# Input stage of a layer: key projection moved between the pool products, with new weight-tile order, weight slots, block numbers and waits on PE, ACT and DVE

A Trainium2 kernel in raw Bass, reviewed for correctness before it was run.

## The reference

~~~python
import jax, jax.numpy as jnp
from jax import lax
import numpy as np
D_MODEL = 1024
BATCH = 1
SEQ = 512
DEPTH = 2
F32 = jnp.float32
CTX_LEN = 256
GRID_W = 64
BRANCH_WIDTH = D_MODEL // 2
N_BRANCH = 3
POOL_GROUPS = 4
POOL_WINDOWS = (2, 4, 8, 16)
POOL_WIDTH = BRANCH_WIDTH
POOL_GDIM = POOL_WIDTH // POOL_GROUPS
M_HEADS = 4
M_HDIM = BRANCH_WIDTH // M_HEADS
M_WIDTH = M_HEADS * M_HDIM
M_CHUNK = 128
A_HDIM = 64
A_Q_HEADS = BRANCH_WIDTH // A_HDIM
A_KV_HEADS = A_Q_HEADS // 4
A_GROUP = A_Q_HEADS // A_KV_HEADS
A_Q_WIDTH = A_Q_HEADS * A_HDIM
A_KV_WIDTH = A_KV_HEADS * A_HDIM
WINDOW = 128
A_BLOCK = 128
ROPE_BASE = 10000.0
ROPE_PAIRS = A_HDIM // 4
D_FF = ((8 * D_MODEL + 3 * 256 - 1) // (3 * 256)) * 256
SPLIT_SIZES = (POOL_WIDTH, M_WIDTH, M_WIDTH, M_WIDTH, M_WIDTH, 2 * M_HEADS, 2 * M_HEADS,
               A_Q_WIDTH, A_KV_WIDTH, A_KV_WIDTH, N_BRANCH * D_MODEL)
IN_WIDTH = sum(SPLIT_SIZES)
DN_ALPHA = (2 * DEPTH) ** 0.25
DN_BETA = (8 * DEPTH) ** -0.25
LN_EPS = 1e-5
kernel_name = 'hybrid_pool_mlstm_swa_dit_trunk'
def _layer_norm(x, g=None, b=None):
    xf = x.astype(F32)
    mu = jnp.mean(xf, -1, keepdims=True)
    var = jnp.mean(jnp.square(xf - mu), -1, keepdims=True)
    y = (xf - mu) * lax.rsqrt(var + LN_EPS)
    if g is not None:
        y = y * g.astype(F32) + b.astype(F32)
    return y.astype(x.dtype)
def _modulate(x, shift, scale):
    return _layer_norm(x) * (1.0 + scale) + shift
def _post_norm(x, y, g, b):
    return _layer_norm(DN_ALPHA * x + y, g, b)
def _swiglu(h, p):
    return (jax.nn.silu(h @ p['w_ffn_gate']) * (h @ p['w_ffn_up'])) @ p['w_ffn_down']
def _project(h, p):
    B, T, _ = h.shape
    offs = np.cumsum(SPLIT_SIZES)[:-1].tolist()
    (a, qm, km, vm, om, ig, fg, qa, ka, va, gates) = jnp.split(h @ p['w_in'], offs, axis=-1)
    def heads(t):
        return t.reshape(B, T, M_HEADS, M_HDIM).transpose(0, 2, 1, 3).astype(F32)
    m_i = (ig.reshape(B, T, 2, M_HEADS).astype(F32) + p['m_b_i']).transpose(2, 0, 3, 1)
    m_f = jax.nn.log_sigmoid(fg.reshape(B, T, 2, M_HEADS).astype(F32) + p['m_b_f']).transpose(2, 0, 3, 1)
    return {
        'pool': a,
        'm_q': heads(qm), 'm_k': heads(km) * (M_HDIM ** -0.5), 'm_v': heads(vm), 'm_o': om,
        'm_i': m_i, 'm_f': m_f,
        'a_q': qa.reshape(B, T, A_Q_HEADS, A_HDIM),
        'a_k': ka.reshape(B, T, A_KV_HEADS, A_HDIM),
        'a_v': va.reshape(B, T, A_KV_HEADS, A_HDIM),
        'gates': gates,
    }
def _pool_mixer(a, pool_w, pool_scale):
    B, T, _ = a.shape
    af = a.astype(F32)
    csum = jnp.concatenate([jnp.zeros((B, 1, POOL_WIDTH), F32), jnp.cumsum(af, axis=1)], axis=1)
    t = jnp.arange(T)
    outs = []
    for g, w in enumerate(POOL_WINDOWS):
        lo = jnp.clip(t - w // 2, 0, T)
        hi = jnp.clip(t - w // 2 + w, 0, T)
        sl = slice(g * POOL_GDIM, (g + 1) * POOL_GDIM)
        mean = (csum[:, hi, sl] - csum[:, lo, sl]) / (hi - lo).astype(F32)[None, :, None]
        outs.append(mean - af[:, :, sl])
    u = jnp.stack(outs, axis=2).astype(a.dtype)
    u = jnp.einsum('btgc,gcd->btgd', u, pool_w).reshape(B, T, POOL_WIDTH)
    return u * pool_scale
def _mlstm_chunk_step(state, xs):
    C, n, m = state
    q, k, v, ig, lf = xs
    L = q.shape[2]
    b = jnp.cumsum(lf, axis=-1)
    causal = jnp.tril(jnp.ones((L, L), bool))
    log_d = jnp.where(causal, b[..., :, None] - b[..., None, :] + ig[..., None, :], -jnp.inf)
    inter = b + m[..., None]
    m_row = jnp.maximum(inter, jnp.max(log_d, axis=-1))
    s = jnp.einsum('bhjd,bhtd->bhjt', q, k) * jnp.exp(log_d - m_row[..., None])
    w_inter = jnp.exp(inter - m_row)
    num = jnp.einsum('bhjt,bhtv->bhjv', s, v) + w_inter[..., None] * jnp.einsum('bhjd,bhdv->bhjv', q, C)
    nq = jnp.sum(s, axis=-1) + w_inter * jnp.einsum('bhjd,bhd->bhj', q, n)
    den = jnp.maximum(jnp.abs(nq), jnp.exp(-m_row))
    h = num / den[..., None]
    b_last = b[..., -1]
    g = b_last[..., None] - b + ig
    m_new = jnp.maximum(b_last + m, jnp.max(g, axis=-1))
    wk = jnp.exp(g - m_new[..., None])
    decay = jnp.exp(b_last + m - m_new)
    C_new = decay[..., None, None] * C + jnp.einsum('bht,bhtd,bhtv->bhdv', wk, k, v)
    n_new = decay[..., None] * n + jnp.einsum('bht,bhtd->bhd', wk, k)
    return (C_new, n_new, m_new), h
def _mlstm_scan(q, k, v, ig, lf, state):
    B, H, T, d = q.shape
    nc = T // M_CHUNK
    def chunks(a):
        return jnp.moveaxis(a.reshape(a.shape[:2] + (nc, M_CHUNK) + a.shape[3:]), 2, 0)
    state, h = lax.scan(_mlstm_chunk_step, state, (chunks(q), chunks(k), chunks(v), chunks(ig), chunks(lf)))
    return jnp.moveaxis(h, 0, 2).reshape(B, H, T, d), state
def _direction_inputs(pt, direction):
    parts = (pt['m_q'], pt['m_k'], pt['m_v'], pt['m_i'][direction], pt['m_f'][direction])
    if direction == 1:
        return tuple(jnp.flip(a, axis=2) for a in parts)
    return parts
def _mlstm_bidirectional(pl, pc):
    B = pl['m_q'].shape[0]
    zero = (jnp.zeros((B, M_HEADS, M_HDIM, M_HDIM), F32), jnp.zeros((B, M_HEADS, M_HDIM), F32),
            jnp.zeros((B, M_HEADS), F32))
    h_lat, h_ctx = None, None
    for direction in range(2):
        hc, state = _mlstm_scan(*_direction_inputs(pc, direction), zero)
        hl, _ = _mlstm_scan(*_direction_inputs(pl, direction), state)
        if direction == 1:
            hc, hl = jnp.flip(hc, axis=2), jnp.flip(hl, axis=2)
        h_lat = hl if h_lat is None else h_lat + hl
        h_ctx = hc if h_ctx is None else h_ctx + hc
    return h_lat, h_ctx
def _mlstm_readout(h, o, norm_w):
    B, H, T, d = h.shape
    mu = jnp.mean(h, -1, keepdims=True)
    var = jnp.mean(jnp.square(h - mu), -1, keepdims=True)
    hn = ((h - mu) * lax.rsqrt(var + LN_EPS)).transpose(0, 2, 1, 3).reshape(B, T, M_WIDTH)
    return (hn * norm_w.astype(F32) * jax.nn.sigmoid(o.astype(F32))).astype(o.dtype)
def _axial_rope_tables(n_tokens):
    rows = n_tokens // GRID_W
    row = jnp.repeat(jnp.arange(rows, dtype=F32), GRID_W)
    col = jnp.tile(jnp.arange(GRID_W, dtype=F32), rows)
    inv = ROPE_BASE ** (-jnp.arange(ROPE_PAIRS, dtype=F32) / ROPE_PAIRS)
    ang = jnp.concatenate([row[:, None] * inv, col[:, None] * inv], axis=-1)
    return jnp.cos(ang), jnp.sin(ang)
def _apply_axial_rope(x, cos, sin):
    B, T, H, d = x.shape
    xr = x.astype(F32).reshape(B, T, H, 2, 2, ROPE_PAIRS)
    x1, x2 = xr[..., 0, :], xr[..., 1, :]
    c = cos.reshape(T, 1, 2, ROPE_PAIRS)
    s = sin.reshape(T, 1, 2, ROPE_PAIRS)
    out = jnp.stack([x1 * c - x2 * s, x2 * c + x1 * s], axis=-2)
    return out.reshape(B, T, H, d).astype(x.dtype)
def _sink_attend(q, ks, vs, masks, sink):
    scale = A_HDIM ** -0.5
    logits = []
    for k, msk in zip(ks, masks):
        s = jnp.einsum('bqhgd,bkhd->bhgqk', q, k).astype(F32) * scale
        if msk is not None:
            s = jnp.where(msk, s, -jnp.inf)
        logits.append(s)
    B, Q = q.shape[:2]
    logits.append(jnp.broadcast_to(sink.astype(F32)[None, :, :, None, None], (B,) + sink.shape + (Q, 1)))
    p = jax.nn.softmax(jnp.concatenate(logits, axis=-1), axis=-1)
    out, off = None, 0
    for v, s in zip(vs, logits[:-1]):
        nk = s.shape[-1]
        o = jnp.einsum('bhgqk,bkhd->bqhgd', p[..., off:off + nk].astype(v.dtype), v)
        out = o if out is None else out + o
        off += nk
    return out
def _windowed_attention(q, k, v, kc, vc, sink):
    B, T = q.shape[:2]
    nb = T // A_BLOCK
    band = 3 * A_BLOCK
    pad = ((0, 0), (A_BLOCK, A_BLOCK), (0, 0), (0, 0))
    kp, vp = jnp.pad(k, pad), jnp.pad(v, pad)
    def block(i):
        start = i * A_BLOCK
        qb = lax.dynamic_slice_in_dim(q, start, A_BLOCK, axis=1)
        kb = lax.dynamic_slice_in_dim(kp, start, band, axis=1)
        vb = lax.dynamic_slice_in_dim(vp, start, band, axis=1)
        qpos = start + jnp.arange(A_BLOCK)
        kpos = start - A_BLOCK + jnp.arange(band)
        valid = ((jnp.abs(qpos[:, None] - kpos[None, :]) <= WINDOW)
                 & (kpos >= 0)[None, :] & (kpos < T)[None, :])
        return _sink_attend(qb, (kb, kc), (vb, vc), (valid, None), sink)
    out = lax.map(block, jnp.arange(nb))
    return jnp.moveaxis(out, 0, 1).reshape(B, T, A_Q_WIDTH)
def _merge(gates, branch_outs, p):
    B, T, _ = gates.shape
    g = jax.nn.sigmoid(gates.astype(F32)).astype(gates.dtype).reshape(B, T, N_BRANCH, D_MODEL)
    y = None
    for i, u in enumerate(branch_outs):
        yi = g[:, :, i] * (u @ p['w_branch'][i])
        y = yi if y is None else y + yi
    return y @ p['w_out']
def _trunk_layer(x, ctx, mod_x, mod_c, p, cos, sin, last):
    sh1, sc1, g1, sh2, sc2, g2 = jnp.split(mod_x, 6, axis=-1)
    csh1, csc1, cg1, csh2, csc2, cg2 = jnp.split(mod_c, 6, axis=-1)
    B, T, _ = x.shape
    px = _project(_modulate(x, sh1, sc1), p)
    pc = _project(_modulate(ctx, csh1, csc1), p)
    pool_x = _pool_mixer(px['pool'], p['pool_w'], p['pool_scale'])
    h_lat, h_ctx = _mlstm_bidirectional(px, pc)
    mlstm_x = _mlstm_readout(h_lat, px['m_o'], p['m_norm_w'])
    qx = _apply_axial_rope(px['a_q'], cos, sin).reshape(B, T, A_KV_HEADS, A_GROUP, A_HDIM)
    kx = _apply_axial_rope(px['a_k'], cos, sin)
    attn_x = _windowed_attention(qx, kx, px['a_v'], pc['a_k'], pc['a_v'], p['attn_sink'])
    mix_x = _merge(px['gates'], (pool_x, mlstm_x, attn_x), p)
    x = _post_norm(x, g1 * mix_x, p['ln1_g'], p['ln1_b'])
    x = _post_norm(x, g2 * _swiglu(_modulate(x, sh2, sc2), p), p['ln2_g'], p['ln2_b'])
    if not last:
        Bc, Lc, _ = ctx.shape
        pool_c = _pool_mixer(pc['pool'], p['pool_w'], p['pool_scale'])
        mlstm_c = _mlstm_readout(h_ctx, pc['m_o'], p['m_norm_w'])
        qc = pc['a_q'].reshape(Bc, Lc, A_KV_HEADS, A_GROUP, A_HDIM)
        attn_c = _sink_attend(qc, (pc['a_k'],), (pc['a_v'],), (None,), p['attn_sink']).reshape(Bc, Lc, A_Q_WIDTH)
        mix_c = _merge(pc['gates'], (pool_c, mlstm_c, attn_c), p)
        ctx = _post_norm(ctx, cg1 * mix_c, p['ln1_g'], p['ln1_b'])
        ctx = _post_norm(ctx, cg2 * _swiglu(_modulate(ctx, csh2, csc2), p), p['ln2_g'], p['ln2_b'])
    return x, ctx
def setup_inputs(seed: int = 0) -> dict:
    key = jax.random.key(seed)
    ks = jax.random.split(key, 24)
    L = DEPTH
    def nrm(k, shape, s):
        return jax.random.normal(k, shape, F32) * s
    return {
        'x': nrm(ks[0], (BATCH, SEQ, D_MODEL), 1.0),
        'c': nrm(ks[1], (BATCH, D_MODEL), 1.0),
        'ctx': nrm(ks[2], (BATCH, CTX_LEN, D_MODEL), 1.0),
        'c_ctx': nrm(ks[3], (D_MODEL,), 1.0),
        'w_mod': nrm(ks[4], (L, D_MODEL, 6 * D_MODEL), 0.5 * D_MODEL ** -0.5),
        'b_mod': nrm(ks[5], (L, 6 * D_MODEL), 0.01),
        'w_in': nrm(ks[6], (L, D_MODEL, IN_WIDTH), D_MODEL ** -0.5),
        'pool_w': nrm(ks[7], (L, POOL_GROUPS, POOL_GDIM, POOL_GDIM), POOL_GDIM ** -0.5),
        'pool_scale': 1.0 + nrm(ks[8], (L, POOL_WIDTH), 0.02),
        'm_b_i': nrm(ks[9], (L, 2, M_HEADS), 0.1),
        'm_b_f': jnp.linspace(3.0, 6.0, M_HEADS, dtype=F32) + nrm(ks[10], (L, 2, M_HEADS), 0.1),
        'm_norm_w': 1.0 + nrm(ks[11], (L, M_WIDTH), 0.02),
        'attn_sink': nrm(ks[12], (L, A_KV_HEADS, A_GROUP), 0.5),
        'w_branch': nrm(ks[13], (L, N_BRANCH, BRANCH_WIDTH, D_MODEL), BRANCH_WIDTH ** -0.5),
        'w_out': nrm(ks[14], (L, D_MODEL, D_MODEL), DN_BETA * D_MODEL ** -0.5),
        'ln1_g': 1.0 + nrm(ks[15], (L, D_MODEL), 0.02),
        'ln1_b': nrm(ks[16], (L, D_MODEL), 0.02),
        'ln2_g': 1.0 + nrm(ks[17], (L, D_MODEL), 0.02),
        'ln2_b': nrm(ks[18], (L, D_MODEL), 0.02),
        'w_ffn_gate': nrm(ks[19], (L, D_MODEL, D_FF), D_MODEL ** -0.5),
        'w_ffn_up': nrm(ks[20], (L, D_MODEL, D_FF), D_MODEL ** -0.5),
        'w_ffn_down': nrm(ks[21], (L, D_FF, D_MODEL), DN_BETA * D_FF ** -0.5),
    }
def reference(x, c, ctx, c_ctx, w_mod, b_mod, w_in, pool_w, pool_scale, m_b_i, m_b_f, m_norm_w,
              attn_sink, w_branch, w_out, ln1_g, ln1_b, ln2_g, ln2_b, w_ffn_gate, w_ffn_up, w_ffn_down):
    cos, sin = _axial_rope_tables(x.shape[1])
    silu_c = jax.nn.silu(c)
    silu_cc = jax.nn.silu(c_ctx)
    for l in range(DEPTH):
        p = {
            'w_in': w_in[l], 'pool_w': pool_w[l], 'pool_scale': pool_scale[l],
            'm_b_i': m_b_i[l], 'm_b_f': m_b_f[l], 'm_norm_w': m_norm_w[l], 'attn_sink': attn_sink[l],
            'w_branch': w_branch[l], 'w_out': w_out[l],
            'ln1_g': ln1_g[l], 'ln1_b': ln1_b[l], 'ln2_g': ln2_g[l], 'ln2_b': ln2_b[l],
            'w_ffn_gate': w_ffn_gate[l], 'w_ffn_up': w_ffn_up[l], 'w_ffn_down': w_ffn_down[l],
        }
        mod_x = (silu_c @ w_mod[l] + b_mod[l])[:, None, :]
        mod_c = silu_cc @ w_mod[l] + b_mod[l]
        x, ctx = _trunk_layer(x, ctx, mod_x, mod_c, p, cos, sin, l == DEPTH - 1)
    return x
_drawn_inputs = setup_inputs
def setup_inputs(seed=0):
    import zlib
    import numpy as np
    out = dict(_drawn_inputs(seed))
    spreads = {}
    factors = {'ctx': 3.78,
     'c_ctx': 3.193,
     'b_mod': 8.0,
     'pool_scale': 37.85,
     'm_b_i': 25.349,
     'm_norm_w': 60.675,
     'attn_sink': 64.0}
    for name, (base, spread) in spreads.items():
        noise = np.random.default_rng([zlib.crc32(name.encode()), seed]).standard_normal(out[name].shape)
        drawn = base * np.exp(spread * noise) if base else spread * noise
        out[name] = __import__('jax').numpy.asarray(drawn.astype(out[name].dtype))
    for name, factor in factors.items():
        out[name] = (out[name] * factor).astype(out[name].dtype)
    return out
~~~

## The kernel before

This version passed the check below.

Parts that the change does not touch are left out, as marked.

~~~python
from contextlib import ExitStack
import numpy as np
import concourse.bass as bass
from concourse import mybir
ALU = mybir.AluOpType
ACT = mybir.ActivationFunctionType
F32 = mybir.dt.float32
F32R = mybir.dt.float32r
BF16 = mybir.dt.bfloat16
AX_X = mybir.AxisListType.X
P = 128
D = 1024
SEQ = 512
CTX = 256
TOK = SEQ + CTX
DEPTH = 2
KB = D // P
NT = TOK // P
LT = SEQ // P
BW = D // 2
UB = BW // P
HEADS = 4
HD = 128
AH = 64
PAIRS = 4
FF = 2816
FB = FF // P
FG = [8, 8, 6]
MB = 6 * KB
SHIFT1, SCALE1, GATE1, SHIFT2, SCALE2, GATE2 = (KB * i for i in range(6))
ALPHA = (2 * DEPTH) ** 0.25
EPS = 1e-5
MASKED = -1e30
PAD = 8
LAT0 = PAD
CTX0 = LAT0 + SEQ + 2 * PAD
PW = CTX0 + CTX + PAD
LATW = LAT0 + SEQ + PAD
SBUF_START, SBUF_END = 16512, 229344
WINDOWS = (2, 4, 8, 16)
MODS_FIRST = 2 * KB
FIRST_RING = 8
IN_TILES = 28
LAYER_TILES = IN_TILES + 48 + KB + sum(2 * g + KB for g in FG)
BLOCKS = 9 + 2 + 4 * HEADS + 6 * KB + KB + sum(2 * g + KB for g in FG)
CONST_ALL, LATE_ALL = 16 * 4, 16 * 3
PART = 3 * KB
HALF = KB // 2
ROWS = 36
ALL = ((0, SEQ), (SEQ, CTX))
LATENT = ((0, SEQ),)
# ... lines 52 to 73 left out
def trunk(nc, x_lat, ctx, cvec, c_lines, w_mod, b_mod, w_tiles, vecs, ifbias, sinks, ln_gb, consts, tables, pool_inv, out):
    with ExitStack() as stack:
        def sem(name):
            return stack.enter_context(nc.semaphore(name))
# ... lines 78 to 208 left out
        ps = stack.enter_context(nc.psum_tensor("ps", [P, 8, 512], F32))
        spill = nc.dram_tensor("res_spill", [TOK, D], F32, kind="Internal").ap()
# ... lines 211 to 297 left out
        STATES = [(s, d) for s in range(NT - 1) for d in range(2)]
        @block.sync
        def _(sp):
# ... lines 301 to 346 left out
            for l in range(DEPTH):
                if l:
                    n = run(n, IN_TILES // 2, (KB, KB))
                    n = run(n, 3 * KB, (KB, UB))
                last = (l + 1) * LAYER_TILES - KB
                n = run(n, (last - n) // 2, (KB, KB))
                n = run(n, KB // 2, (FG[-1], FG[-1]))
        @block.gpsimd
        def _(pool):
            c = Count()
            def low_halves(tiles):
                with pool.Fori(0, tiles // 2) as i:
                    c.enter(i, {hi_done: 4, lo_done[0]: 2, lo_done[1]: 2})
                    for j in range(2):
                        for part in (slice(0, HALF), slice(HALF, KB)):
                            pool.wait_ge(hi_done, c.next(hi_done))
                            nc.gpsimd.tensor_tensor(w_lo[j][:, part, :], raw[j][:, part, :],
                                                    w_hi[j][:, part, :].bitcast(F32),
                                                    ALU.subtract).then_inc(lo_done[j], c.sig(lo_done[j]))
                    c.leave(tiles // 2)
            def gain(n_t):
                pool.wait_ge(tab_in, c.next(tab_in, 32))
# ... lines 369 to 381 left out
        def _(pe):
            c = Count()
            def cut(slot):
                pe.wait_ge(lo_done[slot], c.next(lo_done[slot]))
            def product(slot, buf, k_blocks, rhs, chunks, w0=0, fresh=True, spare=1, parts=None,
                        k_ready=None, only=None):
                begin, end = parts or (0, 3 * k_blocks)
# ... lines 389 to 427 left out
            def first_two(b, chunks, short=0):
                turned = c.now(xt_done)
                for q, (t0, size) in enumerate(chunks):
                    after = sum(n for _, n in chunks[q + 1:])
                    pe.wait_ge(h_ready, turned - 2 * (after + short) // P)
                    for j in range(2):
                        product(j, (b + j) % 2, KB, (h_hi, h_lo), chunks, spare=1 - j, only=q)
            def turn_back(par, chunks):
                pe.wait_ge(tr_free, c.now(tr_done, -1))
                for q, (t0, size) in enumerate(chunks):
                    for t in range(size // P):
                        mm = nc.tensor.transpose(ps[:, 4 + 2 * par + q, t * P:(t + 1) * P],
                                                 y_out[par][:, t0 + t * P:t0 + (t + 1) * P], ident[:])
                mm.then_inc(tr_done, c.sig(tr_done))
            pe.wait_ge(a_step, 1)
            c.next(a_step)
            for m in range(KB):
                slot = 2 * m % FIRST_RING
                modulation(first_raw[slot], first_full[slot], ps[:, 6, 2 * m:2 * m + 2])
            pe.wait_ge(const_in, CONST_ALL)
            pe.wait_ge(late_in, LATE_ALL)
            norm_turns(0)
            arrive(pe, c)
            for l in range(DEPTH):
                chunks = live(l)
                lt = tiles_of(l)
                b0 = c.now(blk_done)
                first_two(b0, chunks, TOK - lt * P)
                for g in range(2, UB):
                    product(g % 2, (b0 + g) % 2, KB, (h_hi, h_lo), chunks)
                if l:
                    pe.wait_ge(h_ready, c.now(xt_done))
                product(0, (b0 + UB) % 2, KB, (h_hi, h_lo), ALL)
                product(1, (b0 + UB + 1) % 2, KB, (h_hi, h_lo), ALL)
                for g in range(UB):
                    pe.wait_ge(pu_ready, c.next(pu_ready))
                    product(0, (b0 + UB + 2 + g) % 2, 1, (pu_hi[g % 2][:].unsqueeze(1), pu_lo[g % 2][:].unsqueeze(1)),
                            chunks, w0=g, fresh=(g == 0))
                arrive(pe, c)
                b = c.now(blk_done)
                product(1, b % 2, KB, (h_hi, h_lo), ALL)
                def rotate(z, bank):
                    nc.tensor.matmul(ps[:, bank, 0:SEQ], rot[:], z[:, 0:SEQ], start=True,
                                     stop=True).then_inc(rot_done, c.sig(rot_done))
                def queries(p, q, bank, parts=(0, PART)):
                    t0, size = chunks[q]
                    pairs = ((w_hi, h_hi), (w_hi, h_lo), (w_lo, h_hi))
                    for n in range(*parts):
                        k, (w, a) = n // 3, pairs[n % 3]
                        if q == 0 and n % (3 * HALF) == 0:
                            cut(p % 2)
                        mm = nc.tensor.matmul(ps[:, bank, 0:size], w[p % 2][:, k, :], a[:, k, t0:t0 + size],
                                              start=n == 0, stop=n == PART - 1)
                    if parts[1] == PART:
                        mm.then_inc(q_done, c.sig(q_done))
                pe.wait_ge(blk_out, c.now(blk_done, 1))
                rotate(kT, 4)
                for q in range(len(chunks)):
                    queries(0, q, 2 * ((b + 1) % 2) + q)
                pe.wait_ge(blk_out, c.now(blk_done))
                for t in range(NT):
                    mm = nc.tensor.transpose(ps[:, 6 + t // 4, (t % 4) * P:(t % 4 + 1) * P],
                                             vT[:, t * P:(t + 1) * P], ident[:])
                mm.then_inc(vt_done, c.sig(vt_done))
# ... lines 492 to 496 left out
                U = units(l)
# ... lines 498 to 500 left out
                def scores(n):
                    p, i, x = U[n]
                    rows = slice(AH * x, AH * x + AH)
                    bank = 2 + 2 * (n % 2)
                    if first + n >= 2:
                        pe.wait_ge(p_exp, first + n - 1)
                    q = qT[p % 2][rows, i * P:(i + 1) * P]
                    b = band(i)
                    if b:
                        width = len(b) * P
                        edge = [(n_, mask16[:, 0 if j < i else 1, :]) for n_, j in enumerate(b) if j != i]
                        nc.tensor.matmul(ps[:, bank, 0:width], q, kT[rows, b[0] * P:(b[-1] + 1) * P],
                                         start=True, stop=not edge)
                        for e, (n_, mask) in enumerate(edge):
                            nc.tensor.matmul(ps[:, bank, n_ * P:(n_ + 1) * P], ident16[:], mask,
                                             start=False, stop=e == len(edge) - 1)
                    nc.tensor.matmul(ps[:, bank + 1, 0:CTX], q, kT[rows, SEQ:TOK], start=True,
                                     stop=True).then_inc(s_done, c.sig(s_done))
                def turn_probs(n):
# ... lines 520 to 527 left out
                def weigh_values(n):
# ... lines 529 to 535 left out
                    mm.then_inc(pv_done, c.sig(pv_done))
                def turn_outputs(n, tiles):
                    pe.wait_ge(pv_evac, first + n)
                    for k, t in enumerate(tiles):
                        mm = nc.tensor.transpose(ps[:, 0, k * P:(k + 1) * P], att[:, t, :], ident[:])
                    mm.then_inc(at_done, c.sig(at_done))
# ... lines 542 to 577 left out
                marks = head_shares(l)
                head_chunks = (chunks, ALL, ALL, chunks)
                def head_product(j, parts=None, spare=1):
                    product(j % 2, (head_b + j) % 2, KB, (h_hi, h_lo), head_chunks[j], spare=spare, parts=parts)
                def beside(hd, place_):
                    if hd + 1 < HEADS:
# ... lines 584 to 679 left out
                def projection(k_blocks, a_hi, a_lo, k_ready=None):
# ... lines 681 to 695 left out
                    turn(1, 0)
                projection(KB, h_hi, h_lo, lambda k: pe.wait_ge(y_split, merged - KB + 1 + k))
                arrive(pe, c)
                norm_turns(l)
# ... lines 700 to 719 left out
        def _(act):
# ... lines 721 to 726 left out
            def high(slot):
                act.wait_ge(raw_full[slot], c.next(raw_full[slot], 16))
                for part in (slice(0, HALF), slice(HALF, KB)):
                    nc.scalar.activation(w_hi[slot][:, part, :], raw[slot][:, part, :], ACT.Copy).then_inc(
                        hi_done, c.sig(hi_done))
            def take(pieces, slot=None):
                act.wait_ge(blk_done, c.next(blk_done))
                if slot is not None:
# ... lines 735 to 737 left out
                ins.then_inc(blk_out, c.sig(blk_out))
            def copy_out(dst, buf, chunks, func=ACT.Copy, rows=slice(0, P), **kw):
                return [lambda q=q, t0=t0, size=size: nc.scalar.activation(
                    dst[rows, t0:t0 + size], ps[rows, 2 * buf + q, 0:size], func, **kw)
                    for q, (t0, size) in enumerate(chunks)]
            def roots(n_t):
                table(ACT.Sqrt)
                act.wait_ge(var_done, c.next(var_done))
                nc.scalar.activation(root[:, 0:n_t], aggr[:, 0:n_t, 1], ACT.Sqrt, bias=eps[:]).then_inc(
                    root_done, c.sig(root_done))
            def modulated(l, shift, scale):
                n_t = NT if shift == SHIFT1 else tiles_of(l)
                roots(n_t)
# ... lines 751 to 755 left out
                for t in range(n_t):
                    s = 0 if t < LT else 1
                    for half in range(2):
# ... lines 759 to 761 left out
                        for k in range(4):
                            kk = 4 * half + k
                            ins = nc.scalar.activation(mod32[half][:, k, :], ps[:, 4 + half, k * P:(k + 1) * P],
                                                       ACT.Identity, scale=modv[l][:, scale + kk, s:s + 1],
                                                       bias=modv[l][:, shift + kk, s:s + 1])
                        ins.then_inc(xt_act, c.sig(xt_act))
            def post_norm(n_t):
                roots(n_t)
                act.wait_ge(stat_done, c.next(stat_done))
                for t in range(n_t):
                    nc.scalar.activation(res[:, t, :], res[:, t, :], ACT.Identity, scale=rstd[:, t:t + 1],
                                         bias=nmr[:, t:t + 1]).then_inc(normed, c.sig(normed))
                c.next(x_new, n_t)
# ... lines 775 to 792 left out
            load_x(0)
            for dst, src in ((vec, vecs), (ifb, ifbias), (rot, consts[1])):
                act.dma_start(dst[:], src).then_inc(late_in, 16)
            act.wait_ge(c_in[0], 16)
# ... lines 797 to 804 left out
            for l in range(DEPTH):
                chunks = live(l)
                lt = tiles_of(l)
                width = chunks[-1][0] + chunks[-1][1]
                b0 = c.now(blk_out)
                if l:
                    act.wait_ge(stored, c.next(stored, 16 * lt))
                for g in range(2):
                    act.dma_start(inv[g][:], pool_inv[g:g + 1, :].partition_broadcast(P)).then_inc(inv_in[g], 16)
                if l:
                    act.drain().then_inc(room, 1)
                for g in range(UB):
                    if g >= 2:
                        act.wait_ge(pu_ready, c.now(pu_ready) + g - 1)
                        act.dma_start(inv[g % 2][:], pool_inv[g:g + 1, :].partition_broadcast(P)).then_inc(inv_in[g % 2], 16)
                    buf = (b0 + g) % 2
                    a = apad[g % 2]
                    pieces = [lambda buf=buf, a=a: nc.scalar.activation(a[:, LAT0:LAT0 + SEQ], ps[:, 2 * buf, 0:SEQ], ACT.Copy)]
                    if len(chunks) > 1:
                        pieces.append(lambda buf=buf, a=a: nc.scalar.activation(a[:, CTX0:CTX0 + CTX], ps[:, 2 * buf + 1, 0:CTX], ACT.Copy))
                    if g == 0:
                        act.wait_ge(py_free, c.next(py_free))
                    take(pieces, g % 2)
                c.next(pu_ready, UB)
                buf = (b0 + UB) % 2
                take([lambda q=q, t0=t0, size=size, dst=dst, r0=r0, j=j, buf=buf: nc.scalar.activation(
                    dst[:, t0:t0 + size], ps[r0:r0 + ROWS, 2 * buf + q, 0:size], ACT.Identity, bias=ifb[:, l, j:j + 1])
                    for j, (dst, r0) in enumerate(((ig, 0), (fg, 64))) for q, (t0, size) in enumerate(ALL)], 0)
                take(copy_out(kT, (b0 + UB + 1) % 2, ALL), 1)
                for g in range(UB):
                    if g >= 2:
                        act.wait_ge(py_free, c.now(py_free) + g - 1)
                    take(copy_out(pool_y[g % 2], (b0 + UB + 2 + g) % 2, chunks, scale=vec[:, l, 0, g:g + 1]),
                         0 if g == UB - 1 else None)
                c.next(py_free, UB)
                over(act, c)
                act.dma_start(cos[:], tables[0]).then_inc(tab_in, 16)
                act.dma_start(sin[:], tables[1]).then_inc(tab_in, 16)
                b = c.now(blk_out)
                take(copy_out(vT, b % 2, ALL), 1)
                def queries_out(p, q, bank):
                    t0, size = chunks[q]
                    act.wait_ge(q_done, c.next(q_done))
                    if q == len(chunks) - 1:
                        high(p % 2)
                    nc.scalar.activation(qT[p % 2][:, t0:t0 + size], ps[:, bank, 0:size], ACT.Copy).then_inc(
                        q_out, c.sig(q_out))
                for q in range(len(chunks)):
                    queries_out(0, q, 2 * ((b + 1) % 2) + q)
                U = units(l)
                first = c.now(p_exp)
                plan = beside_units(l)
                def exponentials(n):
                    p, i, x = U[n]
                    par, q4, bank = n % 2, n % 4, 2 + 2 * (n % 2)
                    nb = len(band(i))
                    act.wait_ge(s_max, first + n + 1)
                    if first + n >= 4:
                        act.wait_ge(pv_evac, first + n - 3)
                    if nb:
                        nc.scalar.activation(probs[par][:, 0:nb, :].rearrange("p a b -> p (a b)"),
                                             ps[:, bank, 0:nb * P], ACT.Exp, scale=AH ** -0.5, bias=negm[:, q4:q4 + 1])
                    head = p + PAIRS * x
                    nc.scalar.activation(esink[:, q4:q4 + 1], negm[:, q4:q4 + 1], ACT.Exp,
                                         bias=sink[:, l, head:head + 1])
                    nc.scalar.activation(probs[par][:, nb:nb + 2, :].rearrange("p a b -> p (a b)"),
                                         ps[:, bank + 1, 0:CTX], ACT.Exp, scale=AH ** -0.5,
                                         bias=negm[:, q4:q4 + 1]).then_inc(p_exp, c.sig(p_exp))
                table(ACT.Exp)
# ... lines 874 to 892 left out
                link(nc.scalar.activation(r_t[:], fg[:], ACT.Abs))
                link(nc.scalar.activation(r_a[:], r_t[:], ACT.Exp, scale=-1.0))
                nc.scalar.activation(r_b[:], r_a[:], ACT.Ln, bias=1.0).then_inc(row_act, c.sig(row_act))
                act.wait_ge(blk_done, c.next(blk_done))
# ... lines 897 to 900 left out
                nc.scalar.activation(r_w[:], r_w[:], ACT.Exp)
                nc.scalar.activation(r_e[:], r_e[:], ACT.Exp, scale=-1.0).then_inc(row_act, c.sig(row_act))
                c.next(row_dve)
                act.wait_ge(blk_done, c.next(blk_done))
# ... lines 905 to 907 left out
                def head_out(hd, j):
                    buf = (b + j) % 2
                    return (lambda: copy_out(hq[hd % 2], buf, chunks),
                            lambda: copy_out(hk[hd % 2], buf, ALL, scale=HD ** -0.5),
                            lambda: copy_out(hv, buf, ALL),
                            lambda: copy_out(ho, buf, chunks, ACT.Sigmoid))[j]()
                for j in range(2):
                    for piece in head_out(0, j):
                        ins = piece()
                    ins.then_inc(blk_out, c.sig(blk_out))
                take(head_out(0, 2), 0)
                take(head_out(0, 3), 1)
                def next_head(hd, place_):
                    if hd + 1 < HEADS:
                        for j in head_ends(l, place_):
                            if j < 3:
                                take(head_out(hd + 1, j), j % 2)
                            else:
                                act.wait_ge(blk_done, c.next(blk_done))
# ... lines 927 to 932 left out
                for hd in range(HEADS):
# ... lines 934 to 948 left out
                    def past_out(t):
# ... lines 950 to 952 left out
                        for d in range(2):
                            row = 32 * d + hd
                            ins = nc.scalar.activation(inter[t % 2][:, d, :], ps[:, 7, d * (HD + 1):(d + 1) * (HD + 1)],
                                                       ACT.Copy, scale=cols[:, t, 2, row:row + 1])
                        ins.then_inc(i_evac, c.sig(i_evac))
                    table(ACT.Exp)
# ... lines 959 to 1017 left out
                for g, blocks in enumerate(FG):
                    b = c.now(blk_out)
                    with act.Fori(0, blocks // 2) as i:
                        c.enter(i, {blk_done: 4, blk_out: 4, raw_full[0]: 32, raw_full[1]: 32, hi_done: 8, a_step: 1, pair_free: 2})
                        table(ACT.Silu)
                        for j in range(2):
                            act.wait_ge(pair_free, c.next(pair_free))
                            take(copy_out(gated[j], b % 2, chunks, ACT.Silu), 0)
                            take(copy_out(value[j], (b + 1) % 2, chunks), 1)
                        c.leave(blocks // 2)
                    last_group = l == DEPTH - 1 and g == len(FG) - 1
# ... lines 1029 to 1040 left out
        def _(dve):
# ... lines 1042 to 1064 left out
            def halves(t):
                for half in range(2):
                    dve.wait_ge(xt_act, c.next(xt_act))
                    hi = h_hi[:, 4 * half:4 * half + 4, t * P:(t + 1) * P]
                    link(v.tensor_copy(hi, mod32[half][:]))
                    v.tensor_tensor(h_lo[:, 4 * half:4 * half + 4, t * P:(t + 1) * P], mod32[half][:],
                                    hi.bitcast(F32), ALU.subtract).then_inc(h_ready, c.sig(h_ready))
            def modulated(n_t, last, first=False):
# ... lines 1073 to 1076 left out
                if first:
                    dve.wait_ge(mod_pe, KB)
                    v.tensor_tensor(modv[0][:, 0:KB, :], ps[:, 6, 0:2 * KB].rearrange("p (a b) -> p a b", b=2),
                                    bmod[:, 0, 0:KB].unsqueeze(2).broadcast_to([P, KB, 2]), ALU.add).then_inc(mod_ready, 1)
                normalised(0)
                for t in range(n_t):
# ... lines 1083 to 1096 left out
            MODULATION = {mod_full[0]: 16, mod_full[1]: 16, mod_done: 2}
# ... lines 1098 to 1116 left out
            v.tensor_scalar(negsink[:], sink[:], -1.0, None, ALU.mult)
            for first in (SCALE1, SCALE2):
                ins = v.tensor_scalar(bmod[:, :, first:first + KB], bmod[:, :, first:first + KB], 1.0, None, ALU.add)
            link(ins)
            dve.wait_ge(c_ready, 1)
            for t in range(KB):
                slot = (2 * t + 1) % FIRST_RING
                modulation(0, KB + t, t % 2, first_raw[slot], first_full[slot])
                if t < NT:
                    dve.wait_ge(x_in[t], c.next(x_in[t], 16))
                    link(sums_of(t))
            dve.wait_ge(late_in, LATE_ALL)
            modulated(NT, None, first=True)
            dve.drain().then_inc(pair_free, c.sig(pair_free, 2))
            dve.drain().then_inc(tr_free, c.sig(tr_free, 2))
            over(dve, c)
            for l in range(DEPTH):
                chunks = live(l)
                lt = tiles_of(l)
                tok = lt * P
                width = PW if len(chunks) > 1 else LATW
                segments = [(0, SEQ, LAT0), (SEQ, CTX, CTX0)][:len(chunks)]
                if l:
                    dve.wait_ge(room, 1)
                v.memset(apad[0][:], 0.0)
                v.memset(apad[1][:], 0.0).then_inc(py_free, c.sig(py_free))
                dve.wait_ge(py_free, c.now(py_free))
                products = c.now(blk_out) + UB + 2
                for g in range(UB):
                    w = WINDOWS[g]
                    a = apad[g % 2]
                    dve.wait_ge(blk_out, c.next(blk_out))
                    dve.wait_ge(inv_in[g % 2], c.next(inv_in[g % 2], 16))
                    src = a
                    for k in range(g + 1):
                        dst = sums[k % 2]
                        n = width - (2 ** (k + 1) - 1)
                        link(v.tensor_tensor(dst[:, 0:n], src[:, 0:n], src[:, 2 ** k:2 ** k + n], ALU.add))
                        src = dst
                    mean = sums[(g + 1) % 2]
                    n = width - 2 * PAD
                    link(v.tensor_tensor(mean[:, PAD:PAD + n], src[:, PAD - w // 2:PAD - w // 2 + n],
                                         inv[g % 2][:, PAD:PAD + n], ALU.mult))
                    for t0, size, at_ in segments:
                        ins = v.tensor_tensor(pool_u[:, t0:t0 + size], mean[:, at_:at_ + size], a[:, at_:at_ + size],
                                              ALU.subtract)
                    link(ins)
                    if g >= 2:
                        dve.wait_ge(blk_out, products + g - 1)
                    link(v.tensor_copy(pu_hi[g % 2][:, 0:tok], pool_u[:, 0:tok]))
                    v.tensor_tensor(pu_lo[g % 2][:, 0:tok], pool_u[:, 0:tok], pu_hi[g % 2][:, 0:tok].bitcast(F32),
                                    ALU.subtract).then_inc(pu_ready, c.sig(pu_ready))
                c.next(blk_out, 2)
                for g in range(UB):
                    dve.wait_ge(blk_out, c.next(blk_out))
                    hi = u_hi[0][:, g, 0:tok]
                    link(v.tensor_copy(hi, pool_y[g % 2][:, 0:tok]))
                    v.tensor_tensor(u_lo[0][:, g, 0:tok], pool_y[g % 2][:, 0:tok], hi.bitcast(F32),
                                    ALU.subtract).then_inc(py_free, c.sig(py_free))
                over(dve, c)
                v.memset(vaug[:, :, :, AH:AH + 1], 1.0)
                dve.wait_ge(tab_in, c.next(tab_in, 32))
                def rotated(z, bank):
                    dve.wait_ge(rot_done, c.next(rot_done))
                    v.tensor_tensor(rope_c[:], z[:, 0:SEQ], cos[:], ALU.mult)
                    link(v.tensor_tensor(rope_s[:], ps[:, bank, :], sin[:], ALU.mult))
                    v.tensor_tensor(z[:, 0:SEQ], rope_c[:], rope_s[:], ALU.add).then_inc(rope_done, c.sig(rope_done))
                rotated(kT, 4)
                dve.wait_ge(vt_done, c.next(vt_done))
                v.tensor_copy(vaug[:, 0:4, :, 0:AH], ps[:, 6, :].rearrange("p (a b d) -> p a b d", a=4, b=2))
                v.tensor_copy(vaug[:, 4:6, :, 0:AH], ps[:, 7, 0:2 * P].rearrange(
                    "p (a b d) -> p a b d", a=2, b=2)).then_inc(vt_evac, c.sig(vt_evac))
                dve.wait_ge(rope_done, c.now(rope_done))
                rotated(qT[0], 4)
                U = units(l)
                plan = beside_units(l)
                def maxima(n):
                    p, i, x = U[n]
                    q4, bank = n % 4, 2 + 2 * (n % 2)
                    head = p + PAIRS * x
                    nb = len(band(i))
                    dve.wait_ge(s_done, c.next(s_done))
# ... lines 1199 to 1207 left out
                def output(n):
# ... lines 1209 to 1213 left out
                    v.tensor_scalar(att[:, i, AH * x:AH * x + AH], ps[:, 1, 0:AH], rden[:, par:par + 1], None,
                                    ALU.mult).then_inc(pv_evac, c.sig(pv_evac))
                def outputs_split(p, tiles):
                    dve.wait_ge(at_done, c.next(at_done))
                    ts = slice(tiles[0] * P, (tiles[-1] + 1) * P)
                    turned = ps[:, 0, 0:len(tiles) * P]
                    link(v.tensor_copy(u_hi[2][:, p, ts], turned))
                    v.tensor_tensor(u_lo[2][:, p, ts], turned, u_hi[2][:, p, ts].bitcast(F32),
# ... lines 1222 to 1236 left out
                def reorder(dst, src, back=False, by=None):
                    for rows, rev in ((slice(0, 32), False), (slice(32, ROWS), True)):
                        for natural, scan in ((slice(SEQ, TOK), slice(0, CTX)), (slice(0, SEQ), slice(CTX, TOK))):
                            a_, b_ = (scan, natural) if back else (natural, scan)
                            s_ = src[rows, a_]
                            if rev:
                                s_ = s_[:, ::-1]
                            if by is None:
                                ins = v.tensor_copy(dst[rows, b_], s_)
                            else:
                                ins = v.tensor_scalar(dst[rows, b_], s_, by, None, ALU.mult)
                    return ins
                v.memset(zeros[:], 0.0)
# ... lines 1250 to 1266 left out
                ends = by_chunk(r_m)[:, :, P - 1:P]
                v.tensor_tensor(r_dec[:].unsqueeze(2), m_in[:, 0:NT].unsqueeze(2), ends, ALU.subtract)
                v.tensor_tensor(by_chunk(r_t), m_in[:, 0:NT].unsqueeze(2).broadcast_to([ROWS, NT, P]), by_chunk(r_m),
                                ALU.subtract)
                v.tensor_tensor(by_chunk(r_w), by_chunk(r_a), ends.broadcast_to([ROWS, NT, P]), ALU.subtract)
# ... lines 1272 to 1382 left out
                for k in range(KB):
                    link(v.tensor_copy(h_hi[:, k, 0:tok], y32[:, k, 0:tok])) if k else None
                    if k == 0:
                        over(dve, c)
                        link(v.tensor_copy(h_hi[:, k, 0:tok], y32[:, k, 0:tok]))
                    v.tensor_tensor(h_lo[:, k, 0:tok], y32[:, k, 0:tok], h_hi[:, k, 0:tok].bitcast(F32),
                                    ALU.subtract).then_inc(y_split, c.sig(y_split))
                def residual(alpha, m0=None, layer=1, sums=False):
# ... lines 1391 to 1449 left out
def constants():
# ... lines 1451 to 1467 left out
    tables = np.stack([np.cos(ang), np.sin(ang)]).astype(np.float32)
    inverse = np.zeros((UB, PW), np.float32)
    for g, w in enumerate(WINDOWS):
        for n, at in ((SEQ, LAT0), (CTX, CTX0)):
            tt = np.arange(n)
            count = np.clip(tt - w // 2 + w, 0, n) - np.clip(tt - w // 2, 0, n)
            inverse[g, at:at + n] = np.float32(1) / count.astype(np.float32)
    return consts, tables, inverse
def blocks_of(w):
    k, m = w.shape[0] // P, w.shape[1] // P
    return w.reshape(k, P, m, P).transpose(2, 1, 0, 3).reshape(m, P, k * P)
def modulation_tiles(w_mod):
    tiles = np.concatenate([blocks_of(w) for w in w_mod])
    rows = w_mod.transpose(0, 2, 1).reshape(tiles.shape)
    return np.concatenate([tiles[:KB], rows[KB:]])
def widened(tiles):
    if tiles.shape[-1] == KB * P:
        return tiles
    out = np.zeros(tiles.shape[:-1] + (KB * P,), tiles.dtype)
    out[..., :tiles.shape[-1]] = tiles
    return out
def layer_tiles(w_in, pool_w, w_branch, w_out, w_gate, w_up, w_down):
    sizes = (BW, BW, BW, BW, BW, 2 * HEADS, 2 * HEADS, BW, P, P, 3 * D)
    a, q, k, v, o, ig, fg, qa, ka, va, gates = np.split(w_in, np.cumsum(sizes)[:-1], axis=1)
    rows = np.zeros((D, P), w_in.dtype)
    for n, part in enumerate((ig, fg)):
        for d in range(2):
            rows[:, 64 * n + 32 * d:64 * n + 32 * d + HEADS] = part[:, HEADS * d:HEADS * (d + 1)]
    qa = qa.reshape(D, 2, PAIRS, AH).transpose(0, 2, 1, 3).reshape(D, BW)
    tiles = [blocks_of(a), blocks_of(rows), blocks_of(ka), widened(pool_w.transpose(1, 0, 2).reshape(1, P, UB * P)),
             blocks_of(va), blocks_of(qa)]
    parts = [blocks_of(z) for z in (q, k, v, o)]
    tiles += [np.stack([z[h] for z in parts]) for h in range(HEADS)]
    branch = [w_branch[0], w_branch[1],
              w_branch[2].reshape(2, PAIRS, AH, D).transpose(1, 0, 2, 3).reshape(BW, D)]
    g = blocks_of(gates).reshape(3, KB, P, KB * P)
    b = np.stack([widened(blocks_of(z)) for z in branch])
    tiles += [np.stack([g, b], axis=2).transpose(1, 0, 2, 3, 4).reshape(6 * KB, P, KB * P)]
    tiles += [blocks_of(w_out)]
    gate, up = blocks_of(w_gate), blocks_of(w_up)
    at = 0
    for n in FG:
        tiles += [np.stack([gate[at:at + n], up[at:at + n]], axis=1).reshape(2 * n, P, KB * P),
                  widened(blocks_of(w_down[at * P:(at + n) * P]))]
        at += n
    return np.concatenate(tiles)
def by_partition(z):
    z = z.reshape(z.shape[:-1] + (-1, P))
    return np.ascontiguousarray(np.moveaxis(z, -1, 0))
def kernel(x, c, ctx, c_ctx, w_mod, b_mod, w_in, pool_w, pool_scale, m_b_i, m_b_f, m_norm_w, attn_sink, w_branch,
           w_out, ln1_g, ln1_b, ln2_g, ln2_b, w_ffn_gate, w_ffn_up, w_ffn_down):
    import concourse.bacc as bacc
    from concourse.bass_utils import run_bass_kernel_spmd
    a = {n: np.asarray(z) for n, z in dict(
        x=x, c=c, ctx=ctx, c_ctx=c_ctx, w_mod=w_mod, b_mod=b_mod, w_in=w_in, pool_w=pool_w, pool_scale=pool_scale,
        m_b_i=m_b_i, m_b_f=m_b_f, m_norm_w=m_norm_w, attn_sink=attn_sink, w_branch=w_branch, w_out=w_out,
        ln1_g=ln1_g, ln1_b=ln1_b, ln2_g=ln2_g, ln2_b=ln2_b, w_ffn_gate=w_ffn_gate, w_ffn_up=w_ffn_up,
        w_ffn_down=w_ffn_down).items()}
    consts, tables, inverse = constants()
    rows = np.zeros((ROWS, DEPTH, 2), np.float32)
    for n, bias in enumerate((a["m_b_i"], a["m_b_f"])):
        for d in range(2):
            rows[32 * d:32 * d + HEADS, :, n] = bias[:, d].T
    arrays = {
        "x_lat": a["x"].reshape(SEQ, D),
        "ctx": a["ctx"].reshape(CTX, D),
        "cvec": by_partition(np.stack([a["c"].reshape(D), a["c_ctx"]])).transpose(0, 2, 1),
        "c_lines": np.stack([a["c"].reshape(D), a["c_ctx"].reshape(D)]).reshape(1, 2 * D),
        "w_mod": modulation_tiles(a["w_mod"]),
        "b_mod": by_partition(a["b_mod"]),
        "w_tiles": np.concatenate([layer_tiles(*(a[n][l] for n in (
            "w_in", "pool_w", "w_branch", "w_out", "w_ffn_gate", "w_ffn_up", "w_ffn_down"))) for l in range(DEPTH)]),
        "vecs": by_partition(np.stack([a["pool_scale"], a["m_norm_w"]], axis=1)),
        "ifbias": rows,
        "sinks": np.ascontiguousarray(np.broadcast_to(a["attn_sink"].reshape(1, DEPTH, 8), (P, DEPTH, 8))),
        "ln_gb": np.stack([a["ln1_g"], a["ln1_b"], a["ln2_g"], a["ln2_b"]], axis=1),
        "consts": consts,
# ... lines 1545 to 1549 left out
    args = {n: nc.dram_tensor(n, z.shape, mybir.dt.from_np(z.dtype), kind="ExternalInput").ap()
            for n, z in arrays.items()}
    out = nc.dram_tensor("out", (SEQ, D), F32, kind="ExternalOutput").ap()
    trunk(nc, out=out, **args)
    result = run_bass_kernel_spmd(nc, [arrays], core_ids=[0])
    return result.results[0]["out"].reshape(1, SEQ, D)
~~~

## The change

The four small pool products depend on the vector engine's split of the pooled values, and two of them reuse the `pu_hi`/`pu_lo` buffers. The change starts the first two products right after the gate rows and places the large key projection before the third, so the tensor engine has work while the later pooled values are prepared. The pool weights move to tile 5 (slot 1) and the key weights to tile 6 (slot 0). Block numbers, evacuations and `blk_out` counts are renumbered to match.

~~~diff
--- before.py
+++ after.py
@@ -457,12 +457,13 @@
                     product(g % 2, (b0 + g) % 2, KB, (h_hi, h_lo), chunks)
                 if l:
                     pe.wait_ge(h_ready, c.now(xt_done))
                 product(0, (b0 + UB) % 2, KB, (h_hi, h_lo), ALL)
-                product(1, (b0 + UB + 1) % 2, KB, (h_hi, h_lo), ALL)
                 for g in range(UB):
+                    if g == 2:
+                        product(0, (b0 + UB + 3) % 2, KB, (h_hi, h_lo), ALL)
                     pe.wait_ge(pu_ready, c.next(pu_ready))
-                    product(0, (b0 + UB + 2 + g) % 2, 1, (pu_hi[g % 2][:].unsqueeze(1), pu_lo[g % 2][:].unsqueeze(1)),
+                    product(1, (b0 + UB + 1 + g + g // 2) % 2, 1, (pu_hi[g % 2][:].unsqueeze(1), pu_lo[g % 2][:].unsqueeze(1)),
                             chunks, w0=g, fresh=(g == 0))
                 arrive(pe, c)
                 b = c.now(blk_done)
                 product(1, b % 2, KB, (h_hi, h_lo), ALL)
@@ -829,14 +830,15 @@
                 buf = (b0 + UB) % 2
                 take([lambda q=q, t0=t0, size=size, dst=dst, r0=r0, j=j, buf=buf: nc.scalar.activation(
                     dst[:, t0:t0 + size], ps[r0:r0 + ROWS, 2 * buf + q, 0:size], ACT.Identity, bias=ifb[:, l, j:j + 1])
                     for j, (dst, r0) in enumerate(((ig, 0), (fg, 64))) for q, (t0, size) in enumerate(ALL)], 0)
-                take(copy_out(kT, (b0 + UB + 1) % 2, ALL), 1)
                 for g in range(UB):
+                    if g == 2:
+                        take(copy_out(kT, (b0 + UB + 3) % 2, ALL), 0)
                     if g >= 2:
                         act.wait_ge(py_free, c.now(py_free) + g - 1)
-                    take(copy_out(pool_y[g % 2], (b0 + UB + 2 + g) % 2, chunks, scale=vec[:, l, 0, g:g + 1]),
-                         0 if g == UB - 1 else None)
+                    take(copy_out(pool_y[g % 2], (b0 + UB + 1 + g + g // 2) % 2, chunks, scale=vec[:, l, 0, g:g + 1]),
+                         1 if g == UB - 1 else None)
                 c.next(py_free, UB)
                 over(act, c)
                 act.dma_start(cos[:], tables[0]).then_inc(tab_in, 16)
                 act.dma_start(sin[:], tables[1]).then_inc(tab_in, 16)
@@ -1140,9 +1142,9 @@
                     dve.wait_ge(room, 1)
                 v.memset(apad[0][:], 0.0)
                 v.memset(apad[1][:], 0.0).then_inc(py_free, c.sig(py_free))
                 dve.wait_ge(py_free, c.now(py_free))
-                products = c.now(blk_out) + UB + 2
+                products = c.now(blk_out) + UB + 1
                 for g in range(UB):
                     w = WINDOWS[g]
                     a = apad[g % 2]
                     dve.wait_ge(blk_out, c.next(blk_out))
@@ -1165,11 +1167,11 @@
                         dve.wait_ge(blk_out, products + g - 1)
                     link(v.tensor_copy(pu_hi[g % 2][:, 0:tok], pool_u[:, 0:tok]))
                     v.tensor_tensor(pu_lo[g % 2][:, 0:tok], pool_u[:, 0:tok], pu_hi[g % 2][:, 0:tok].bitcast(F32),
                                     ALU.subtract).then_inc(pu_ready, c.sig(pu_ready))
-                c.next(blk_out, 2)
+                c.next(blk_out)
                 for g in range(UB):
-                    dve.wait_ge(blk_out, c.next(blk_out))
+                    dve.wait_ge(blk_out, c.next(blk_out, 2 if g == 2 else 1))
                     hi = u_hi[0][:, g, 0:tok]
                     link(v.tensor_copy(hi, pool_y[g % 2][:, 0:tok]))
                     v.tensor_tensor(u_lo[0][:, g, 0:tok], pool_y[g % 2][:, 0:tok], hi.bitcast(F32),
                                     ALU.subtract).then_inc(py_free, c.sig(py_free))
@@ -1493,10 +1495,10 @@
     for n, part in enumerate((ig, fg)):
         for d in range(2):
             rows[:, 64 * n + 32 * d:64 * n + 32 * d + HEADS] = part[:, HEADS * d:HEADS * (d + 1)]
     qa = qa.reshape(D, 2, PAIRS, AH).transpose(0, 2, 1, 3).reshape(D, BW)
-    tiles = [blocks_of(a), blocks_of(rows), blocks_of(ka), widened(pool_w.transpose(1, 0, 2).reshape(1, P, UB * P)),
-             blocks_of(va), blocks_of(qa)]
+    tiles = [blocks_of(a), blocks_of(rows), widened(pool_w.transpose(1, 0, 2).reshape(1, P, UB * P)),
+             blocks_of(ka), blocks_of(va), blocks_of(qa)]
     parts = [blocks_of(z) for z in (q, k, v, o)]
     tiles += [np.stack([z[h] for z in parts]) for h in range(HEADS)]
     branch = [w_branch[0], w_branch[1],
               w_branch[2].reshape(2, PAIRS, AH, D).transpose(1, 0, 2, 3).reshape(BW, D)]
~~~

## The check

The check is the build for the chip, then a run in the instruction-level simulator with its race detector on. The run must end, and the outputs must be finite and agree with the reference within bounds. The ways it can end:

A. it passes
B. a data race: two accesses to the same memory (SBUF, PSUM or DRAM) that nothing orders, a PSUM bank conflict among them
C. a semaphore race: a wait that different increments can meet, or an increment or clear that is not ordered with a wait and can change what the wait sees
D. deadlock or hang: instructions wait on each other for ever, whether the build finds the cycle, the simulator stops, or the run times out
E. NaN or inf turns up in an output or on the way
F. wrong values: finite, but they differ from the reference by more than the check allows
G. a read of memory that was never written or still holds another tile's data, or an access out of bounds
H. the build refuses the kernel: no space, an operand or instruction that the hardware rules do not allow, or a check of the builder such as low-precision accumulation
I. the chip stops the program with an error

## The review, before the run

Tiles, slots and blocks are counted from the start of a layer. `LAYER_TILES` is 152, which is even, so tile parity equals slot in both layers.

**Block numbers and PSUM buffers.** The rows are block 4. The formula `b0 + UB + 1 + g + g // 2` gives 5, 6, 8 and 9, and the key block is `b0 + UB + 3` = 7. PE and ACT use the same expressions in the same order, and buffers still alternate. Safe.

**DVE counts on `blk_out`.** The pool inputs take 4, the rows 1, then 1, 1, 2, 1, for a total of 10 as before. The wait for g = 2 steps over the key block. `products + g - 1` asks for 6 blocks out at g = 2 and 7 at g = 3, which are the readers of `pu_hi[0]` and `pu_hi[1]`. Safe.

**`pool_y` reuse.** ACT still waits on `py_free` at g >= 2, and `py_free` increments are unchanged. Safe.

**Host layout.** The order is now a(4), rows, pool, ka, va, qa. PE reads rows from slot 0, pool from slot 1, ka from slot 0 and va from slot 1, so the slots match. In the later layer all 28 input tiles load at full width. The layer 0 loader is not shown. Shapes, dtypes and arithmetic are unchanged.

**Weight conversion order.** This is the place that deserves the least trust. `take(pieces, slot)` waits for the block and then, from the shape of the omitted lines, calls `high(slot)` to convert the next tile of that slot. GpSimd makes the low halves in a fixed order, `for j in range(2)`, slots 0, 1, 0, 1. It waits only on one shared counter: `pool.wait_ge(hi_done, c.next(hi_done))`. That counter identifies a tile only if ACT calls `high` in strictly alternating slots.

- Before: takes used 0,1,0,1 (pool inputs), 0 (rows), 1 (kT), 0 (last pool product), 1 (vT), then the queries from 0. This alternates.
- After: 0,1,0,1 (pool inputs), 0 (rows), **0 (kT), 1 (last pool product), 1 (vT)**, then the queries from 0. The conversions run as tile 6, tile 8, tile 7, tile 9.

In `hi_done` values, tile 6 brings the count to 14. The key take then calls `high(0)` for tile 8 and raises it to 15 and 16. Its raw load needs only tile 6's low half, so nothing blocks it. GpSimd's next trip is j = 1, tile 7, and waits for exactly 15 and 16. It is released by the wrong tile and runs `w_lo[1] = raw[1] - w_hi[1]` too early. The consequences are:

- PE is still due to read `w_lo[1]` for pool products g = 2 and g = 3 (blocks 8 and 9). Only blocks up to 7 are ordered before this write. The first half that GpSimd writes holds all four pool weight blocks.
- The `raw[1]` read has no wait on `raw_full[1]` for tile 7 before it, only ACT's wait for tile 8's load, which SP issued later on the same queue. ACT's wait on `raw_full[1]` for tile 7 comes later, in the take for g = 3.
- `w_hi[1]` still holds the pool weights, and ACT rewrites it for tile 7 with nothing ordering that after GpSimd's read.
- `lo_done[1]` is signalled early. PE's va product can then read `w_hi[1]` while ACT writes it. The loader, assuming it recycles a raw slot on `lo_done`, may also put tile 9 into `raw[1]` before tile 7 is converted. That is downstream of the early GpSimd access.

**Hang.** Totals per semaphore still balance, and tile 8's load does not need tile 7's low half. No cycle found.

**Values.** If races were ignored, the value weights and the last pool products would be corrupted but finite. The detector should report the unordered `w_lo[1]` or `raw[1]` access first, in layer 0.

Chances: A 3%, B 80%, C 6%, D 4%, E 1%, F 4%, G 1%, H 1%, I 0%.

Forecast: B.

## The result

The version failed with a data race.

~~~text
RaceCondition: Single-core race (core 0)
WRITE(w_lo1_54) without proper synchronization with prior op READ(w_lo1_54) which is PE instruction #418, but this WRITE is only synchronized with PE instructions through #412.
Prior Instruction I-1304 :  PE Matmult out=[dt.float32@ps_set+512:[[4096, 128], [1, 256]]] in=[dt.float32r@pu_hi0_118_set+512:[[768, 128], [1, 256]], dt.float32r@w_lo1_54_set+256:[[1024, 128], [1, 128]]] start_tensor_calc=False stop_tensor_calc=True tile_size=(128, 128) tile_position=(0, 0)  update:S[blk_done]++1
Current Instruction I-706 :  PL TensorTensor wait:S[hi_done]>=R[Pool_tmp_703] out=[dt.float32r@w_lo1_54_set:[[1024, 128], [1, 512]]] in=[dt.float32@raw1_50_set:[[1024, 128], [1, 512]], dt.float32@w_hi1_52_set:[[1024, 128], [1, 512]]] op=AluOpType.subtract  update:S[lo_done1]++1
~~~

## The repair

A later version passed the same check. Against the failing version:

~~~diff
--- before.py
+++ after.py
@@ -827,23 +827,24 @@
                         act.wait_ge(py_free, c.next(py_free))
                     take(pieces, g % 2)
                 c.next(pu_ready, UB)
                 buf = (b0 + UB) % 2
                 take([lambda q=q, t0=t0, size=size, dst=dst, r0=r0, j=j, buf=buf: nc.scalar.activation(
                     dst[:, t0:t0 + size], ps[r0:r0 + ROWS, 2 * buf + q, 0:size], ACT.Identity, bias=ifb[:, l, j:j + 1])
                     for j, (dst, r0) in enumerate(((ig, 0), (fg, 64))) for q, (t0, size) in enumerate(ALL)], 0)
                 for g in range(UB):
                     if g == 2:
-                        take(copy_out(kT, (b0 + UB + 3) % 2, ALL), 0)
+                        take(copy_out(kT, (b0 + UB + 3) % 2, ALL))
                     if g >= 2:
                         act.wait_ge(py_free, c.now(py_free) + g - 1)
                     take(copy_out(pool_y[g % 2], (b0 + UB + 1 + g + g // 2) % 2, chunks, scale=vec[:, l, 0, g:g + 1]),
                          1 if g == UB - 1 else None)
+                high(0)
                 c.next(py_free, UB)
                 over(act, c)
                 act.dma_start(cos[:], tables[0]).then_inc(tab_in, 16)
                 act.dma_start(sin[:], tables[1]).then_inc(tab_in, 16)
                 b = c.now(blk_out)
                 take(copy_out(vT, b % 2, ALL), 1)
                 def queries_out(p, q, bank):
                     t0, size = chunks[q]
                     act.wait_ge(q_done, c.next(q_done))
~~~

## Which parts matter

Each of these was run through the same check:

- only the part of the repair at lines 836 to 836 (from `take(copy_out(kT, (b0 + UB + 3) % 2, ALL), 0)`) of the failing version: failed with a data race ("RaceCondition: Single-core race (core 0) / READ(raw0_49) without proper synchronization with prior op WRITE(raw0_49) that updates raw_full0 to 96, but this READ only waited on raw_full0 >= 80. The prior op is SDMA packets on HWDGE queue of SP (qSPDynamicHW) engines 0,1,2,3,4,5,6,7,8,9,10,11,12,13,14,15 (#28 on engine 0). / Prior Instruction I-254 :  SP DMACopy out=[dt.float32@raw0_49_set:[[1024, 128], [1, 1024]], R64[SP_bcreg0_lo:SP_bcreg0_hi]] in=[dt.float32@w_tiles_set:R[SP_tmp_252][[1024, 128], [1, 1024]], R64[SP_bcreg0_lo:SP_bcreg0_hi]] queue=qSPDyna")
- only the part of the repair at lines 841 to 841 (from `c.next(py_free, UB)`) of the failing version: failed with a data race, as before

## Why

**The fault.** The key evacuation converts a weight tile out of turn: `take(copy_out(kT, (b0 + UB + 3) % 2, ALL), 0)`. ACT makes the high halves with `high(slot)`, and `take` is given the slot to convert next. GpSimd makes the low halves in the fixed order `for j in range(2)`. The only wait printed in that loop is on one counter that both slots share: `pool.wait_ge(hi_done, c.next(hi_done))`. The counter says how many halves are ready, not which tile they belong to.

**The arithmetic.** Count tiles from the start of layer 0. Each tile adds two to `hi_done`, so tile k gives 2k+1 and 2k+2.

- The pool input takes pass slots 0, 1, 0, 1 and convert tiles 2 to 5. The rows take passes 0 and converts tile 6, which brings the count to 14.
- The key take passes 0 again. It converts tile 8 and raises the count to 15 and 16.
- GpSimd's fourth trip at j = 1 is for tile 7 in slot 1. It waits for 15 and 16, so tile 8 releases it.
- The last pool product's take passes 1 and would convert tile 7 only then.

GpSimd therefore writes `w_lo[1]` while that slot still holds the pool weights.

**The message.** The write is `w_lo1` over `[1, 512]` from offset 0, the first half (blocks 0 to 3). The prior read is `w_lo1_54_set+256` with `pu_hi0`, which is g = 2 with `w0=g` at 2 × 128 = 256. Its output is 256 columns wide, the context chunk, and it carries the `blk_done` increment. So it is the last matmul of that product. That product has 3 pairs × 2 chunks = 6 matmuls. This fits #413 to #418, with #412 as the end of the key product, the block ACT waited for before converting tile 8. The g = 3 product also still needs the slot; the message does not mention it.

**The repair.** The key take loses its slot, and `high(0)` is added after the loop. The conversions become tile 6 (rows), 7 (last pool product), 8 (the new call), 9 (vT). They alternate again, so 15 and 16 once more mean tile 7. By then ACT has waited for the g = 3 product, so PE has finished with the pool weights. This cures the cause: the count again names the right tile.

**The parts.** Both lines are needed, and nothing in the repair is unrelated.

- The added call alone leaves the key take converting in slot 0 too early, and the run failed as before.
- The dropped slot alone loses a conversion. After tile 7, the vT take converts tile 9 and supplies 17 and 18, the values GpSimd expects for tile 8. GpSimd can then signal `lo_done[0]` although tile 8 has no high half. The message fits: `raw_full0` reaches 96 at slot 0's sixth load (tile 10), while a read waited only for 80, the fifth (tile 8).

**Not settled.** The second message does not print its reading instruction; ACT's late conversion of tile 8 is the likely one. The first message reports a race on `w_lo1` alone; `raw1` and `w_hi1` appear in it just as operands of the GpSimd instruction. It does not show the `w_hi[1]` read or the early `lo_done[1]` as separate reports, though both follow from the same early trip. No run shows the values.

## On a chip

Harm on the chip is likely but depends on timing, and it was not run. Engines are ordered only by semaphores (the Trainium skill, "Trainium Architecture — The Big Picture"), and the code has none between GpSimd's write and the third pool product. If GpSimd goes early, `raw[1] - w_hi[1]` mixes two different tiles, so the result is not a small correction and both the pool products and the value projection can be finite but wrong.

## The review in hindsight

The review was right, in letter and in mechanism. The deciding step was to list the slots ACT passes to `take`, "0 (rows), **0 (kT), 1 (last pool product), 1 (vT)**", and set them against GpSimd's fixed `for j in range(2)`. It saw that `hi_done` is shared by both slots, put numbers on it (14 after tile 6, then 15 and 16 from tile 8), and named `w_lo[1]` and the third and fourth pool products. The tool's pair is GpSimd's write against the g = 2 read, ordered only as far as a point that fits the end of block 7, as the review said.

It took the call of `high(slot)` inside `take` from "the shape of the omitted lines". The repair bears this out, because a bare `high(0)` replaces the slot argument. It left open whether `w_lo[1]` or `raw[1]` would be reported first; the run printed `w_lo1`. No step in it is contradicted by the runs.

## What to carry to other kernels

When work is reordered around a double-buffered weight pipeline, list every producer call in its new order and compare it with the fixed order of the consumer. Tile parity and block numbers can all be right while a side effect, here the conversion inside an evacuation, comes out of turn. A counter shared by two slots identifies a buffer only if the producer calls come in the order in which the consumer takes the slots, here strict alternation. When such a call is moved, remove it from the old place and add it at the new one together: each half of this repair alone still raced.
